# A change to a kernel

A Trainium2 kernel in raw Bass. Each change is traced through the code before it is run; then its result is given, and at the end why.

## The inputs

From the reference program:

~~~python
D_MODEL = 1024
BATCH = 1
SEQ = 128
DEPTH = 4
DEC_BATCH = 1
DEC_SEQ = 256
PAST_LEN = 128
GRID_W = 64
N_MIXERS = 3
N_A = (DEPTH + 2) // 3
N_B = (DEPTH + 1) // 3
N_C = DEPTH // 3
N_MOD = 9
D_FF = ((8 * D_MODEL // 3 + 127) // 128) * 128
EPS = 1e-6
H_A = D_MODEL // 128
DK_A = 128
DV_A = 128
INNER_A = H_A * DV_A
CONV_K = 5
CHUNK = 64
H_B = D_MODEL // 128
DH_B = 64
Q_BLOCK = 128
ROPE_BASE = 10000.0
POOL_WINDOWS = (2, 4, 8, 16)
POOL_GW = D_MODEL // 4
kernel_name = 'hybrid_diffusion_prefix_trunk_step'
F32 = jnp.float32
_drawn_inputs = setup_inputs
def setup_inputs(seed: int = 0) -> dict:
    key = jax.random.key(seed)
    ks = iter(jax.random.split(key, 40))
    D = D_MODEL
    def nrm(shape, s=1.0):
        return jax.random.normal(next(ks), shape, F32) * s
    inp = {}
    inp['x_prompt'] = nrm((BATCH, SEQ, D))
    inp['x_sample'] = nrm((DEC_BATCH, DEC_SEQ, D))
    inp['state_a'] = nrm((DEC_BATCH, N_A, 2, H_A, DK_A, DV_A), 0.1)
    inp['cache_k'] = nrm((DEC_BATCH, N_B, PAST_LEN, H_B, 2 * DH_B))
    inp['cache_v'] = nrm((DEC_BATCH, N_B, PAST_LEN, H_B, 2 * DH_B))
    inp['c'] = nrm((DEC_BATCH, D))
    inp['c_ctx'] = nrm((D,))
    inp['w_mod'] = nrm((DEPTH, D, N_MOD * D), 0.5 * D ** -0.5)
    inp['b_mod'] = nrm((DEPTH, N_MOD * D), 0.01)
    inp['norm_g'] = 1.0 + nrm((DEPTH, 3, D), 0.02)
    inp['ffn_wg'] = nrm((DEPTH, 2, D, D_FF), D ** -0.5)
    inp['ffn_wu'] = nrm((DEPTH, 2, D, D_FF), D ** -0.5)
    inp['ffn_wd'] = nrm((DEPTH, 2, D_FF, D), D_FF ** -0.5)
    inp['a_w_in'] = nrm((N_A, D, 4 * INNER_A + 4 * H_A), D ** -0.5)
    inp['a_conv'] = nrm((N_A, CONV_K, 3 * INNER_A), CONV_K ** -0.5)
    a_val = jax.random.uniform(next(ks), (N_A, 2, H_A), F32, minval=1.0, maxval=16.0)
    inp['a_A_log'] = jnp.log(a_val)
    dt = jnp.exp(jax.random.uniform(next(ks), (N_A, 2, H_A), F32,
                                    minval=math.log(1e-3), maxval=math.log(1e-1)))
    inp['a_dt_bias'] = dt + jnp.log(-jnp.expm1(-dt))
    inp['a_norm_g'] = 1.0 + nrm((N_A, DV_A), 0.02)
    inp['a_w_out'] = nrm((N_A, INNER_A, D), INNER_A ** -0.5)
    inp['b_w_qkv'] = nrm((N_B, D, 3 * H_B * 2 * DH_B), D ** -0.5)
    inp['b_lam'] = nrm((N_B, 4, DH_B), 0.1)
    inp['b_norm_g'] = 1.0 + nrm((N_B, 2 * DH_B), 0.02)
    inp['b_w_out'] = nrm((N_B, H_B * 2 * DH_B, D), (H_B * 2 * DH_B) ** -0.5)
    inp['c_w_pool'] = nrm((N_C, 4, POOL_GW, POOL_GW), POOL_GW ** -0.5)
    inp['c_scale'] = 1.0 + nrm((N_C, D), 0.02)
    inp['final_g'] = 1.0 + nrm((D,), 0.02)
    return inp
def setup_inputs(seed=0):
    import zlib
    import numpy as np
    out = dict(_drawn_inputs(seed))
    spreads = {}
    factors = {'a_norm_g': 8.0, 'b_norm_g': 92.78, 'c_scale': 138.377, 'final_g': 21.105}
    for name, (base, spread) in spreads.items():
        noise = np.random.default_rng([zlib.crc32(name.encode()), seed]).standard_normal(out[name].shape)
        drawn = base * np.exp(spread * noise) if base else spread * noise
        out[name] = __import__('jax').numpy.asarray(drawn.astype(out[name].dtype))
    for name, factor in factors.items():
        out[name] = (out[name] * factor).astype(out[name].dtype)
    return out
~~~

## The kernel

This version passes the check below. Parts that the changes do not touch are left out, as marked.

~~~python
import math
import numpy as np
import concourse.bass as bass
from concourse import mybir
from concourse.alu_op_type import AluOpType as ALU
F32 = mybir.dt.float32
F32R = mybir.dt.float32r
BF16 = mybir.dt.bfloat16
ACT = mybir.ActivationFunctionType
AX = mybir.AxisListType
P = 128
D = 1024
KT = D // P
# ... lines 14 to 19 stand in the diff
N_MOD = 9
EPS = 1e-6
HEADS = D // P
CONV = 5
PAST = 128
DH = 64
CHANNEL_SPANS = ((0, TP), (TP, T))
PART = KT * P
POOL_WINDOWS = (2, 4, 8, 16)
GROUP = 4
# ... lines 30 to 32 left out
BLK = 16
# ... lines 34 to 38 left out
MOD_ON_PE = (1, 3, 5, 7, 9)
# ... lines 40 to 56 left out
POOL_W = POOL_PAD + TP + POOL_PAD + TS + POOL_PAD
# ... lines 58 to 60 left out
PROBS = 4
# ... lines 62 to 72 left out
        self.name, self.units, self.last_parts, self.index = name, units, last_parts, index
# ... lines 74 to 76 left out
class Unit:
    def __init__(self, phase, k, body=0):
        n = phase.n0 + k
        self.phase, self.k = phase, k
        self.n = n + 2 * body
        self.slot = n % 2
        self.landed = 16 * (n // 2 + body + 1)
        self.local = k + 2 * body
        self.parts_before = phase.parts0 + 3 * (k + 2 * body)
        last = k == phase.units - 1
        self.parts = phase.last_parts if last else 3
        self.first_two = isinstance(self.n, int) and self.n < 2
    def split_count(self, q):
        return self.parts_before + q + 1
    def width(self, q):
        return KT * AB if self.phase.name == "a_in" and self.k == self.phase.units - 1 and q == 2 else PART
def build(nc, inp, out, stages=3 * DEPTH):
    phases = []
    for name, units, last, index in weight_phases():
# ... lines 96 to 98 left out
    phases = [ph for ph in phases if stage_of(ph) < stages]
    by_stage = {}
    for ph in phases:
        by_stage.setdefault(stage_of(ph), []).append(ph)
    def phase_of(n):
        return next(ph for ph in phases if ph.n0 <= n < ph.n0 + ph.units)
    def following(unit):
# ... lines 106 to 108 left out
        nxt = phase_of(n)
# ... lines 110 to 115 left out
        which = 2 if ph.name == "b_in" else q
# ... lines 117 to 122 left out
    def done(unit, q):
        return unit.n + 1 - (unit.phase.missing0 if q == 2 else 0)
# ... lines 125 to 143 left out
    def xT_base(r):
        return KT * (r - (r > 7))
    base = nc.sbuf_base + (-nc.sbuf_base) % 64
    top = [base]
    def place(name, shape, dtype=F32, at=None):
        size = int(np.prod(shape[1:])) * 4
        if at is None:
            at = top[0]
            top[0] += size + (-size) % 32
        assert at + size <= nc.sbuf_usable_end, (name, at + size, nc.sbuf_usable_end)
        return nc.alloc_sbuf_tensor_at(name, shape, dtype, offset=at)
    region_raw = top[0]
    raw = place("raw", [P, 2, 3, PART])
    region_m = top[0]
# ... lines 158 to 165 stand in the diff
    tri = place("tri", [P, 2, P])
    cond = place("cond", [P, 2, D])
    rope_tab = place("rope_tab", [P, 2, 2, DH])
    cols = place("cols", [P, COLS])
    rows = place("rows", [P, ROWS])
    modv = place("modv", [P, 2, N_MOD * KT, 2])
    scale_col = place("scale_col", [P, KT, 2])
    gate_col = place("gate_col", [P, KT, 2])
    sumsq = place("sumsq", [P, NT * HEADS])
    rstd = place("rstd", [P, NT * HEADS])
# ... lines 176 to 180 left out
    cond_cols = at_small[:, 48:48 + 2 * KT]
    lam_prod = place("lam_prod", [P, 2, DH])
    region_w = top[0]
    split_hi = place("split_hi", [P, 2, 3, PART], F32R)
    split_lo = place("split_lo", [P, 2, 3, PART], F32R)
    region_r = top[0]
# ... lines 187 to 192 stand in the diff
    hid_hi = place("hid_hi", [P, 2, T], F32R, at=region_r + 42 * KB)
    hid_lo = place("hid_lo", [P, 2, T], F32R, at=region_r + 45 * KB)
    final_row = place("final_row", [P, D], at=region_r)
    mod_junk = place("mod_junk", [P, D], at=region_r + 8 * KB)
    mod_at = [region_w + 8 * KB * i for i in range(6)] + [region_a + 8 * KB * i for i in range(4)]
    mod_first = [place(f"mod_first{i}", [P, MOD_TILES, D], at=at) for i, at in enumerate(mod_at)]
    dn_const = place("dn_const", [P, 11 * BLK * 4], at=region_m + 8 * KB)
# ... lines 200 to 229 left out
    rope_b = place("rope_b", [P, D], at=region_r + 48 * KB)
    qT = place("qT", [P, HEADS, T], at=region_w)
    kT = place("kT", [P, HEADS, T + PAST], at=region_w + 12 * KB)
    prob = place("prob", [P, PROBS, 2, T], at=region_w + 28 * KB)
    probT = place("probT", [P, 2, T], at=region_w + 40 * KB)
    hpad = place("hpad", [P, KT, POOL_W], at=region_r)
    pool_tmp = place("pool_tmp", [P, 3, POOL_W], at=region_r + 14 * KB)
    inv_count = place("inv_count", [P, 4, POOL_OUT], at=region_r + 36 * KB)
# ... lines 238 to 243 stand in the diff
    x_in = sem("x_in")
    cond_in, cond_ready = sem("cond_in"), sem("cond_ready")
    pool_init = sem("pool_init")
    raw_landed = [sem(f"raw_landed{i}") for i in range(2)]
    hi_ready, lo_ready = sem("hi_ready"), sem("lo_ready")
    part_done = [sem(f"part_done{q}") for q in range(3)]
    mod_landed = [sem(f"mod_landed{i}") for i in range(2)]
    mod_first_landed = [sem(f"mod_first_landed{i}") for i in range(len(mod_first))]
    mod_first_sum, mod_sum, mod_mm, mod_copied = (sem(n) for n in ("mod_first_sum", "mod_sum", "mod_mm", "mod_copied"))
    mask_in = sem("mask_in")
    scale_ready, diag_ready = sem("scale_ready"), sem("diag_ready")
    gate_mm, gate_ready = sem("gate_mm"), sem("gate_ready")
    res_prod, res_pool, res_dve = sem("res_prod"), sem("res_pool"), sem("res_dve")
# ... lines 257 to 262 stand in the diff
    oss_ready, orstd_ready, ohat_ready = sem("oss_ready"), sem("orstd_ready"), sem("ohat_ready")
    otr_ready, on_ready, ohi_ready, oT_ready = sem("otr_ready"), sem("on_ready"), sem("ohi_ready"), sem("oT_ready")
    osq_ready = sem("osq_ready")
# ... lines 266 to 283 left out
    hpad_zero, hpad_ready, count_in = sem("hpad_zero"), sem("hpad_ready"), sem("count_in")
    CONSTS = 5
    def f32(ap):
# ... lines 287 to 292 stand in the diff
        layer, which = divmod(r, 3)
        return MOD_UNITS * layer + (which + 1) * 3 * KT // MOD_TILES
    def mod_operand(m):
# ... lines 296 to 304 left out
    def mod_unit(eng, weights, landed, count, m, layer, unit):
        eng.wait_ge(landed, count)
        for i, (t, c) in enumerate(((0, 0), (1, 0), (0, 1), (1, 1))):
            if not (isinstance(m, int) and m == 0 and i == 0):
                eng.wait_ge(*mod_count(m, i))
            eng.scalar_tensor_tensor(mod_junk[:], weights[:, t], 1.0, cond[:, c], ALU.mult, ALU.mult,
                                     accum_out=mod_column(layer, unit, t, c)).then_inc(mod_count(m, 1)[0], 1)
# ... lines 312 to 323 left out
    CHUNK_OF = ((0, 0), (1, 2), (2, 1))
# ... lines 325 to 353 left out
    SM_X, SM_G, SM_GC, SM_TOTAL, SM_EG, SM_GLAST, SM_EKD, SM_NBEG, SM_BETA, SM_B, SM_ABS, SM_NSP = range(12)
# ... lines 355 to 369 left out
    def tail_index(layer):
        return layer - (layer > 2)
# ... lines 372 to 464 left out
    def _(pool):
# ... lines 466 to 508 left out
        def delta_net(layer):
# ... lines 510 to 561 left out
            for w in range(1, WAVES):
# ... lines 563 to 574 left out
                for j in range(4):
# ... lines 576 to 581 left out
                    else:
# ... lines 583 to 585 left out
                        pool.tensor_tensor(W_O[2][j], W_O[2][j], dn_o[:, CHUNK_OF[2][d], heads_of(quad)], ALU.add).then_inc(w_pool[j], 1)
# ... lines 587 to 593 left out
        for r in range(NORMS):
            kind = ("ffn", "abca"[r // 3], "ffn")[r % 3]
# ... lines 596 to 609 left out
        for t in range(NT):
            pool.wait_ge(y_ready, t + 1)
            dst = out["y_prompt"] if t == 0 else out["y_sample"][(t - 1) * P:t * P]
            pool.dma_start(dst, xhat[:, t]).then_inc(stored, 16)
    @block.scalar
    def _(act):
        steps = Steps(act, act_seq)
        def round_part(unit, q):
            if q >= unit.parts:
                return
            if q == 0:
                act.wait_ge(raw_landed[unit.slot], unit.landed)
            if not unit.first_two:
                which, count = release(unit, q)
                act.wait_ge(part_done[which], count)
            w = unit.width(q)
            act.activation(split_hi[:, unit.slot, q, 0:w], raw[:, unit.slot, q, 0:w], ACT.Copy).then_inc(hi_ready, 1)
# ... lines 627 to 630 left out
        act.activation(cond_cols, cond_cols, ACT.Silu).then_inc(cond_ready, 1)
        act.activation(cond[:], cond[:], ACT.Silu).then_inc(cond_ready, 1)
        act.wait_ge(x_in, 16 * NT)
        for t in range(NT):
            if t:
                act.wait_ge(sumsq_ready, t)
            act.activation(scratch[:].rearrange("p r c -> p (r c)")[:, 0:D], x[:, t], ACT.Square,
                           accum_out=sumsq[:, t:t + 1]).then_inc(sumsq_ready, 1)
        act.wait_ge(*mod_count(6))
        act.wait_ge(mod_mm, 3)
        act.wait_ge(consts_in, 16 * CONSTS)
        round_unit(Unit(phases[0], 0))
        def gate_rows(r):
# ... lines 644 to 657 stand in the diff
                act.wait_ge(tr_ready, KT * r + k + 1)
                if k >= 4 and not to_pad:
                    act.wait_ge(xT_ready, xT_base(r) + k - 3)
                if k == 0 and to_pad:
                    act.wait_ge(hpad_zero, 1)
                for c, (lo, hi) in enumerate(CHANNEL_SPANS):
                    pad = POOL_PAD * (c + 1)
                    dst = hpad[:, k, lo + pad:hi + pad] if to_pad else scratch[:, k % 4, lo:hi]
# ... lines 666 to 672 stand in the diff
                for u in range(2):
                    k = u if first else ph.units - 2 + u if last else u
                    unit = Unit(ph, k, 0 if first or last else b)
                    nxt = following(unit) if (last and u == 1) else Unit(ph, k + 1, 0 if first or last else b)
                    j = unit.local
                    par = u % 2
# ... lines 679 to 694 stand in the diff
        def proj_a(ph):
            a = ph.index // 3
            def copy_padded(i, w, unit, q):
                act.wait_ge(part_done[q], done(unit, q))
                if not (isinstance(i, int) and i < 2):
                    act.wait_ge(conv_step, CONV_STEPS * (24 * a + i - 1))
                for c, (lo, hi) in enumerate(CHANNEL_SPANS):
# ... lines 702 to 710 left out
                act.activation(scratch[:, 2 + w % 2, 0:CONV_OUT], scratch[:, w % 2, 0:CONV_OUT], ACT.Copy, scale=weight).then_inc(first_tap, 1)
            def silu(i, w):
                act.wait_ge(conv_step, CONV_STEPS * (24 * a + i + 1))
                for c, (lo, hi) in enumerate(CHANNEL_SPANS):
                    pad = 2 * CONV_PAD * c // 2
                    dst = qkvz[:, bass.ds(i, 1), lo:hi].rearrange("p o c -> p (o c)")
                    ins = act.activation(dst, scratch[:, 2 + w % 2, lo + pad:hi + pad], ACT.Silu)
                ins.then_inc(conv_silu, 1)
            def body(b, first):
                for u in range(2):
                    unit = Unit(ph, u, 0 if first else b)
                    nxt = Unit(ph, u + 1, 0 if first else b)
# ... lines 723 to 735 left out
            for k in range(8, ph.units):
                unit = Unit(ph, k)
                nxt = Unit(ph, k + 1) if k + 1 < ph.units else None
                for q in range(3):
# ... lines 740 to 744 left out
                    act.wait_ge(part_done[q], done(unit, q))
                    act.activation(qkvz[:, i], ps[PROJ_BANK[i % 3]][:, 0:T], ACT.Copy).then_inc(tile_used, 1)
                    for e in (2 * (i - 24), 2 * (i - 24) + 1):
# ... lines 748 to 752 left out
                        act.activation(row, row, ACT.Exp, scale=-0.5).then_inc(r_ready, 1)
            def turned_values(heads):
                for h in heads:
                    act.wait_ge(tokT_done, 16 * a + h + 1)
                    act.activation(dn_v[:, :, h], ps[2 + h % 2][:, 0:T].rearrange("p (c e) -> p c e", c=NT), ACT.Copy).then_inc(tok_v, 1)
# ... lines 758 to 764 left out
            act.activation(flat(SM_ABS), flat(SM_ABS), ACT.Ln, bias=ones[:, 0:1]).then_inc(ab_exp, 1)
# ... lines 766 to 768 left out
            act.activation(gcT[0:MAPS], ps[5][0:MAPS, 0:T].rearrange("p (i c) -> p i c", i=3), ACT.Copy).then_inc(gcT_copied, 1)
# ... lines 770 to 773 left out
        def delta_net(layer):
            a = layer // 3
            def decay(n, dst, c, d, quad, which):
                act.wait_ge(decay_mm, N_DECAY * a + n + 1)
                for h in range(GROUP):
                    bias = dn_small[:, which, c, d, GROUP * quad + h:GROUP * quad + h + 1]
# ... lines 780 to 799 left out
            for w in range(WAVES):
# ... lines 801 to 806 left out
                for j in range(4 if w else 0):
# ... lines 808 to 810 left out
                    for h in range(GROUP):
                        at = GROUP * quad + h
                        ins = act.activation(W_O[w][j][:, h], ps[4 + j][:, P * h:P * h + P], ACT.Copy,
                                             scale=dn_small[:, SM_EG, CHUNK_OF[w][d], d, at:at + 1])
# ... lines 815 to 822 left out
            for j in OUT_ORDER:
# ... lines 824 to 826 left out
                act.activation(sq_tmp[:, t, heads_of(quad)], dn_o[:, t, heads_of(quad)], ACT.Square).then_inc(o_sq, 1)
        def tail(layer, kind, out_ph):
            m = tail_index(layer)
            for t in range(0 if kind == "a" else NT):
                act.activation(sq_tmp[:, t], at_o[:, t], ACT.Square).then_inc(osq_ready, 1)
            round_unit(Unit(out_ph, 0))
            for h in range(HEADS):
# ... lines 834 to 836 left out
                else:
# ... lines 838 to 840 left out
                    act.activation(row, ps[6 + h % 2][:, 0:T], ACT.Copy, scale=at_small[:, AT_NORM:AT_NORM + 1]).then_inc(on_ready, 1)
                    act.wait_ge(on_ready, HEADS * layer + h + 1)
                act.activation(xT_hi[:, h], row, ACT.Copy).then_inc(ohi_ready, 1)
                if h in (1, 5):
                    round_unit(Unit(out_ph, 1 + h // 5))
            nxt = following(Unit(out_ph, out_ph.units - 1))
            if nxt:
                round_unit(nxt)
        def attention(ph):
# ... lines 850 to 853 left out
            for k in range(ph.units):
                unit = Unit(ph, k)
                for t in range(NT):
                    if k + 1 < ph.units:
                        round_part(Unit(ph, k + 1), t)
                    act.wait_ge(part_done[t], done(unit, t))
                    lo, end = 3 * P * k, 3 * P * (k + 1)
# ... lines 861 to 867 left out
            for h in range(HEADS):
                act.wait_ge(head_tr, 2 * h + 1)
                act.activation(qT[:, h], ps[h % 2][:, 0:T], ACT.Copy, scale=DH ** -0.5).then_inc(q_head, 1)
            items = NT * HEADS
            for i in range(items + 2):
                if i < items:
                    par, slot, keys = i % 2, i % PROBS, P if i % NT == 0 else T
# ... lines 875 to 882 left out
                if i >= 2:
                    j = i - 2
                    par, keys = j % 2, P if j % NT == 0 else T
# ... lines 886 to 888 left out
                    act.activation(probT[:, par, 0:keys], ps[4 * par + 2][:, 0:keys], ACT.Copy).then_inc(pT_copied, 1)
# ... lines 890 to 893 left out
        def pooling(ph):
            round_unit(following(Unit(ph, 0)))
            layer = ph.index
            for k in range(KT):
                act.wait_ge(on_ready, KT * layer + k + 1)
                act.activation(xT_hi[:, k], scratch[:, k % 4, 0:T], ACT.Copy).then_inc(ohi_ready, 1)
# ... lines 900 to 908 stand in the diff
                tail(r // 3, "a", phs[1])
            if kind == "b":
                attention(phs[0])
                tail(r // 3, "b", phs[1])
            if kind == "c":
                pooling(phs[0])
        norm(NORMS)
    @block.vector
    def _(dve):
        steps = Steps(dve, dve_seq)
        def rest_part(unit, q):
            if q >= unit.parts:
                return
            w = unit.width(q)
            dve.wait_ge(hi_ready, unit.split_count(q))
            dve.tensor_tensor(split_lo[:, unit.slot, q, 0:w], raw[:, unit.slot, q, 0:w],
                              f32(split_hi[:, unit.slot, q, 0:w]), ALU.subtract).then_inc(lo_ready, 1)
# ... lines 926 to 928 left out
        def vectors(r):
            par, v0 = vec_of(r)
# ... lines 931 to 935 left out
        def gates(r):
            if r:
                vectors(r)
            par, v0 = vec_of(r)
            gate = modv[:, par, v0 + 2 * KT:v0 + 3 * KT]
            if r % 3 != 1:
                steps.settle(dve.tensor_scalar(gate_col[:], gate, 0.5, None, ALU.mult))
            elif r == 7:
                cs = cols[:, COL_C_SCALE:COL_C_SCALE + KT].rearrange("p (k o) -> p k o", o=1).to_broadcast([P, KT, 2])
                steps.settle(dve.tensor_tensor(gate_col[:], gate, cs, ALU.mult))
            else:
                steps.settle(dve.tensor_copy(gate_col[:], gate))
            if r:
                dve.wait_ge(gate_mm, 4 * r)
            for c in range(2):
                i = ident[:].rearrange("p (o c) -> p o c", o=1).to_broadcast([P, KT, P])
                dve.tensor_tensor(diag[:, c], i, gate_col[:, :, c:c + 1].to_broadcast([P, KT, P]),
                                  ALU.mult).then_inc(diag_ready, 1)
        def scales(r):
            par, v0 = vec_of(r)
            steps.settle(dve.tensor_scalar(scale_col[:], modv[:, par, v0 + KT:v0 + 2 * KT], 1.0, None, ALU.add))
            g = cols[:, COL_NORM_G + KT * r:COL_NORM_G + KT * (r + 1)].rearrange("p (k o) -> p k o", o=1)
            dve.tensor_tensor(scale_col[:], scale_col[:], g.to_broadcast([P, KT, 2]), ALU.mult).then_inc(scale_ready, 1)
        def normalised_rows(r):
# ... lines 960 to 984 stand in the diff
            def body(b, first, last):
                if last and r + 1 < NORMS:
                    gates(r + 1)
                for u in range(2):
                    k = u if first else ph.units - 2 + u if last else u
                    body_of = 0 if first or last else b
                    unit = Unit(ph, k, body_of)
                    nxt = following(unit) if (last and u == 1) else Unit(ph, k + 1, body_of)
                    j = unit.local
# ... lines 994 to 1003 stand in the diff
                        rest_part(nxt, 2)
                    for step, m, slot, landed, layer in mod_steps(f, b, first, last):
                        if step == u:
                            mod_unit(dve, mod_raw[:, slot], mod_landed[slot], landed, m, layer, m - MOD_UNITS * layer)
            bodies(dve, FT // 2, body)
        def residual(r, last_unit):
            dve.wait_ge(gate_ready, 4 * r + 4)
            for i in range(2 * NT):
# ... lines 1012 to 1014 left out
                elif half == 0:
                    for q in range(last_unit.parts):
                        dve.wait_ge(part_done[q], done(last_unit, q))
                span = slice(512 * half, 512 * half + 512)
                dve.tensor_tensor(xhat[:, t, span], ps[i][:], gate_bc[:, min(t, 1), span], ALU.mult).then_inc(res_prod, 1)
            for half in range(2):
                span = slice(512 * half, 512 * half + 512)
                dve.wait_ge(res_prod, 6 * r + 2 * NT - 1 + half)
                dve.tensor_tensor(x[:, NT - 1, span], x[:, NT - 1, span], xhat[:, NT - 1, span], ALU.add).then_inc(res_dve, 1)
        def proj_a(ph):
            a = ph.index // 3
            def convolve(i, w):
                dve.wait_ge(first_tap, 24 * a + i + 1)
                for tap in range(1, CONV):
                    weight = cols[:, bass.ds(COL_CONV + 24 * CONV * a + CONV * i + tap, 1)]
                    for part, (lo, hi) in enumerate(CONV_PARTS):
                        src, dst = scratch[:, w % 2, lo + tap:hi + tap], scratch[:, 2 + w % 2, lo:hi]
                        if tap > 1:
                            dve.wait_ge(conv_step, CONV_STEPS * (24 * a + i) + len(CONV_PARTS) * (tap - 2) + part + 1)
                        dve.scalar_tensor_tensor(dst, src, weight, dst, ALU.mult, ALU.add).then_inc(conv_step, 1)
            def body(b, first):
                for u in range(2):
                    nxt = Unit(ph, u + 1, 0 if first else b)
# ... lines 1038 to 1044 left out
            def square(e):
                dve.wait_ge(conv_silu, 24 * a + (24 if e < 2 else e + 1))
                if e >= 2:
                    dve.wait_ge(ss_done, 16 * a + e - 1)
                dve.tensor_tensor(scratch[:, e % 2, 0:T], qkvz[:, e], qkvz[:, e], ALU.mult).then_inc(sq_ready, 1)
# ... lines 1050 to 1059 left out
            for k in range(8, ph.units):
                nxt = Unit(ph, k + 1) if k + 1 < ph.units else None
                if nxt is None:
                    dve.wait_ge(part_done[2], done(Unit(ph, k), 2))
# ... lines 1064 to 1203 left out
        def tail(layer, kind, out_ph):
# ... lines 1205 to 1230 left out
            nxt = following(Unit(out_ph, out_ph.units - 1))
            if nxt:
                rest_unit(nxt)
        def attention(ph):
# ... lines 1235 to 1252 left out
            for i in range(items + 3):
                if i < items:
                    par, slot, keys = i % 2, i % PROBS, P if i % NT == 0 else T
# ... lines 1256 to 1260 left out
                if 1 <= i <= items:
                    j = i - 1
                    slot, keys = j % PROBS, P if j % NT == 0 else T
# ... lines 1264 to 1270 left out
                    dve.scalar_tensor_tensor(p0, p1, second, p0, ALU.mult, ALU.add).then_inc(prob_done, 1)
# ... lines 1272 to 1275 left out
        def rotate():
            dve.wait_ge(qkv_copied, 6 * NT)
            groups = D // DH
            for t in range(1, NT):
                cos = rope_tab[:, t - 1, 0:1].to_broadcast([P, groups, DH])
                sin = rope_tab[:, t - 1, 1].rearrange("p (o b i f) -> p o b i f", o=1, b=2, i=2)
                for v in (at_q, at_k):
# ... lines 1283 to 1290 left out
                    dve.tensor_tensor(v[:, t], rope_a[:], rope_b[:], ALU.add).then_inc(roped, 1)
                    dve.wait_ge(roped, 2 * (t - 1) + (1 if v is at_q else 2))
        def pooling(ph):
            layer = ph.index
            dve.wait_ge(count_in, 16)
            def rest(k):
                dve.wait_ge(ohi_ready, KT * layer + k + 1)
                dve.tensor_tensor(xT_lo[:, k], scratch[:, k % 4, 0:T], f32(xT_hi[:, k]), ALU.subtract).then_inc(oT_ready, 1)
            for k in range(KT):
# ... lines 1300 to 1303 left out
                for _ in range(k // 2):
                    lo, hi = 2 * reach, POOL_W - 2 * reach
# ... lines 1306 to 1310 left out
                for c, (lo, hi) in enumerate(CHANNEL_SPANS):
                    gap = POOL_PAD * c
                    ins = dve.tensor_tensor(scratch[:, k % 4, lo:hi], mean[:, lo + gap:hi + gap],
                                            hpad[:, k, lo + gap + POOL_PAD:hi + gap + POOL_PAD], ALU.subtract)
# ... lines 1315 to 1318 left out
                    rest_unit(following(Unit(ph, 0)))
            rest(KT - 1)
        for m in MOD_ON_DVE:
# ... lines 1322 to 1342 stand in the diff
                tail(r // 3, "a", phs[1])
            if kind == "b":
                attention(phs[0])
                tail(r // 3, "b", phs[1])
            if kind == "c":
                pooling(phs[0])
            if r + 1 < NORMS and kind in "bc":
                gates(r + 1)
            residual(r, Unit(phs[-1], phs[-1].units - 1))
        dve.wait_ge(rstd_ready, NT * NORMS + NT)
        dve.wait_ge(count_in, 16 * (stages > 7) + 16)
        for t in range(NT):
            steps.settle(dve.tensor_scalar(xhat[:, t], x[:, t], rstd[:, t:t + 1], None, ALU.mult))
            dve.tensor_tensor(xhat[:, t], xhat[:, t], final_row[:], ALU.mult).then_inc(y_ready, 1)
    @block.tensor
    def _(pe):
        def three(out, w_hi, w_lo, a_hi, a_lo, start, stop, weights_stationary=True):
            pairs = ((w_hi, a_hi), (w_hi, a_lo), (w_lo, a_hi))
            for i, (w, a) in enumerate(pairs if weights_stationary else ((w_hi, a_hi), (w_lo, a_hi), (w_hi, a_lo))):
                lhsT, rhs = (w, a) if weights_stationary else (a, w)
                ins = pe.matmul(out, lhsT, rhs, start=start and i == 0, stop=stop and i == 2)
            return ins
        def gate_rows(r):
            pe.wait_ge(diag_ready, 2 * r + 2)
            for i in range(4):
                if r:
# ... lines 1369 to 1393 stand in the diff
                    for half in range(2):
                        c = slice(512 * half, 512 * half + 512)
                        tok = slice(t * P, (t + 1) * P)
                        ins = three(ps[2 * t + half][:], split_hi[:, unit.slot, 2, c], split_lo[:, unit.slot, 2, c],
                                    hid_hi[:, par, tok], hid_lo[:, par, tok], first, last, weights_stationary=False)
                    if last and t < NT - 1:
                        ins.then_inc(sub_done, 1)
                ins.then_inc(part_done[2], 1)
            def body(b, first, last):
                for u in range(2):
                    k = u if first else ph.units - 2 + u if last else u
                    body_of = 0 if first or last else b
# ... lines 1406 to 1428 stand in the diff
                    if last and u == 1:
                        down(unit, u, s0 + j + 1, False, True)
            bodies(pe, FT // 2, body)
        def proj_a(ph):
            a = ph.index // 3
            xb = xT_base(3 * ph.index + 1)
            def tile(i, w, unit, q):
# ... lines 1436 to 1438 left out
                for k in range(KT):
                    if isinstance(i, int) and i == 0:
                        pe.wait_ge(xT_ready, xb + k + 1)
# ... lines 1442 to 1444 left out
                ins.then_inc(part_done[q], 1)
# ... lines 1446 to 1454 left out
            for k in range(8, ph.units):
                unit = Unit(ph, k)
                for q in (2, 0, 1) if k == ph.units - 1 else range(3):
                    i = 3 * k + q
                    if i < 4 * HEADS:
                        tile(i, i, unit, q)
                        for e in (2 * (i - 24), 2 * (i - 24) + 1):
# ... lines 1462 to 1464 left out
                            pe.matmul(ps[e % 2][:, 0:T], ones[:], scratch[:, e % 2, 0:T], start=True, stop=True).then_inc(ss_done, 1)
# ... lines 1466 to 1476 left out
                    ins.then_inc(part_done[2], 1)
# ... lines 1478 to 1485 left out
        def turn_tokens(a, tiles):
            for h in tiles:
# ... lines 1488 to 1493 left out
                at, bank = (16 + h, 2 + h % 2) if h < HEADS else (h, 2 + h % 4)
# ... lines 1495 to 1497 left out
        def delta_net(layer):
# ... lines 1499 to 1518 left out
            def exponents(n, which, mask):
                c, quad = MAP_ORDER[n % (2 * N_MAP) // 2]
                d, bank = n % 2, 2 + n % 4
# ... lines 1522 to 1587 left out
                def turn(j):
                    for h in range(GROUP):
                        ins = pe.transpose(ps[4 + j][:, h * P:(h + 1) * P], W_C[w][j][:, h], ident[:])
                    ins.then_inc(w_mm[j], 1)
# ... lines 1592 to 1641 left out
            def turn(h):
                if o is dn_o and h % GROUP == 0:
                    pe.wait_ge(o_scaled, 4 * (layer // 3) + 3 + h // GROUP)
                if h >= 2:
                    pe.wait_ge(on_ready, HEADS * layer + h - 1)
                for t in range(NT):
                    ins = pe.transpose(ps[6 + h % 2][:, t * P:(t + 1) * P], o[:, t, h], ident[:])
                ins.then_inc(otr_ready, 1)
# ... lines 1650 to 1666 left out
        def attention(ph):
            xb = xT_base(3 * ph.index + 1)
            for k in range(ph.units):
                unit = Unit(ph, k)
                pe.wait_ge(lo_ready, unit.split_count(2))
                for t in range(NT):
# ... lines 1673 to 1675 left out
                    for kk in range(KT):
                        if k == 0 and t == 0:
                            pe.wait_ge(xT_ready, xb + kk + 1)
# ... lines 1679 to 1682 left out
                    ins.then_inc(part_done[t], 1)
# ... lines 1684 to 1700 left out
            for i in range(items + 3):
                if i < items:
                    h, t, par = i // NT, i % NT, i % 2
# ... lines 1704 to 1711 left out
                if 2 <= i < items + 2:
                    j = i - 2
                    par, tiles = j % 2, 1 if j % NT == 0 else NT
# ... lines 1715 to 1720 left out
                if i >= 3:
                    j = i - 3
                    h, t, par = j // NT, j % NT, j % 2
# ... lines 1724 to 1731 left out
        def pooling(ph):
            pe.wait_ge(hpad_ready, KT)
            unit = Unit(ph, 0)
            for g in range(4):
                q, side = g // 2, g % 2
                pe.wait_ge(lo_ready, unit.split_count(q))
                pe.wait_ge(oT_ready, oT_base(ph.index) + 2 * g + 2)
# ... lines 1739 to 1745 left out
                if side:
                    ins.then_inc(part_done[q], 1)
        pe.wait_ge(cond_ready, 1)
        for i, m in enumerate(MOD_ON_PE):
            weights, landed, count = mod_operand(m)
            w = weights.rearrange("p t c -> p (t c)")
            pe.wait_ge(landed, count)
# ... lines 1753 to 1759 stand in the diff
        pe.wait_ge(pool_init, 1)
# ... lines 1761 to 1769 stand in the diff
                tail(r // 3, phs[1], dn_o)
            if kind == "b":
                attention(phs[0])
                tail(r // 3, phs[1], at_o)
            if kind == "c":
                pooling(phs[0])
# ... lines 1776 to 1798 left out
        for lo, n in ((0, TP), (TP + POOL_PAD, TS)):
# ... lines 1800 to 1804 left out
def lay_out(a):
# ... lines 1806 to 1809 left out
    ffn = []
# ... lines 1811 to 1858 left out
~~~

## The check

Each version is built for the chip and then run in the instruction-level simulator with its race detector on. The run must end, and the outputs must be finite and agree with the reference within bounds. A version can fail by a data race, a semaphore race, a deadlock, NaN or inf, wrong values, a read of memory that it has not written, or a refusal by the build. The simulator fills memory that was never written with NaN and refuses most reads of bytes that still belong to an earlier tile.

## Change 1, to the kernel above

~~~diff
--- before.py
+++ after.py
@@ -14,6 +14,7 @@
 DEPTH = 4
 TP, TS = 128, 256
 T = TP + TS
+TC = T + 2
 NT = T // P
 D_FF = 2816
 FT = D_FF // P
@@ -158,8 +159,9 @@
     mod_raw = place("mod_raw", [P, 2, MOD_TILES, D])
     x = place("x", [P, NT, D])
     region_a = top[0]
-    xT_hi = place("xT_hi", [P, KT, T], F32R)
-    xT_lo = place("xT_lo", [P, KT, T], F32R)
+    xS_hi = place("xS_hi", [P, KT, TC], F32R)
+    xS_lo = place("xS_lo", [P, KT, TC], F32R)
+    xT_hi, xT_lo = xS_hi[:, :, 0:T], xS_lo[:, :, 0:T]
     gate_bc = place("gate_bc", [P, 2, D])
     ident = place("ident", [P, P])
     ones = place("ones", [P, P])
@@ -187,6 +189,10 @@
     KB = 1024
     scratch = place("scratch", [P, 4, SCRATCH_W], at=region_r + 48 * KB)
     diag = place("diag", [P, 2, KT, P], at=region_r)
+    up_n = place("up_n", [P, 2, TC], at=region_r + 12 * KB)
+    gate_n = place("gate_n", [P, 2, TC], at=region_r + 12 * KB + 3104)
+    rstd_bc = place("rstd_bc", [P, TC], at=region_r + 12 * KB + 6208)
+    rstd_diag = place("rstd_diag", [P, NT, P], at=region_r + 12 * KB + 7776)
     xhat = place("xhat", [P, NT, D], at=region_r + 24 * KB)
     silu_g = place("silu_g", [P, 2, T], at=region_r + 36 * KB)
     hidden = place("hidden", [P, 2, T], at=region_r + 39 * KB)
@@ -238,6 +244,8 @@
     ps = [nc.alloc_psum_tensor(f"bank{i}", [P, 512], F32) for i in range(8)]
     BANK_GATE, BANK_UP = 6, 7
     NORM_BANK = (6, 7, 4, 5, 0, 1, 2, 3)
+    FFN_NORM_BANK = (6, 7, 0, 1, 2, 3, 4, 5)
+    BANK_RSTD, BANK_MOD = 4, 5
     PROJ_BANK = (6, 7, 5)
     sem = nc.alloc_semaphore
     consts_in = sem("consts_in")
@@ -257,6 +265,9 @@
     sumsq_ready, rstd_ready, xhat_ready = sem("sumsq_ready"), sem("rstd_ready"), sem("xhat_ready")
     sub_done, first_tap = sem("sub_done"), sem("first_tap")
     tr_ready, xn_ready, xT_ready = sem("tr_ready"), sem("xn_ready"), sem("xT_ready")
+    tr_first, hi_first, hi_rest = sem("tr_first"), sem("hi_first"), sem("hi_rest")
+    rdiag_ready, rstd_mm, rstd_copied = sem("rdiag_ready"), sem("rstd_mm"), sem("rstd_copied")
+    bc_ones, shift_hi, gate_norm, up_norm = sem("bc_ones"), sem("shift_hi"), sem("gate_norm"), sem("up_norm")
     silu_done, prod_done, hid_hi_done, hid_done = (sem(s) for s in ("silu_done", "prod_done", "hid_hi_done", "hid_done"))
     dve_seq, act_seq, pool_seq = sem("dve_seq"), sem("act_seq"), sem("pool_seq")
     y_ready, stored = sem("y_ready"), sem("stored")
@@ -287,6 +298,8 @@
         return ap.bitcast(F32)
     def vec_of(r):
         return r // 3 % 2, 3 * KT * (r % 3)
+    def xn_base(r):
+        return KT * tail_index(r // 3)
     def added(r, t):
         return (res_pool, 4 * r + 2 * t + 2) if t < NT - 1 else (res_dve, 2 * r + 2)
     def mod_needed(r):
@@ -644,14 +657,28 @@
             for i in range(4):
                 act.wait_ge(gate_mm, 4 * r + i + 1)
                 act.activation(gate_bc[:, i // 2, (i % 2) * 512:(i % 2) * 512 + 512], ps[i][:], ACT.Copy).then_inc(gate_ready, 1)
+        def square(r, t):
+            act.wait_ge(*added(r - 1, t))
+            act.activation(xhat[:, t], x[:, t], ACT.Square, accum_out=sumsq[:, t:t + 1]).then_inc(sumsq_ready, 1)
+        def ffn_norm(r, f):
+            if r:
+                square(r, 0)
+            act.wait_ge(scale_ready, r + 1)
+            for k in range(KT):
+                act.wait_ge(tr_first, KT * f + k + 1)
+                act.activation(xT_hi[:, k, 0:TP], ps[FFN_NORM_BANK[k]][:, 0:TP], ACT.Copy, scale=scale_col[:, k, 0:1]).then_inc(hi_first, 1)
+            for k in range(KT):
+                act.wait_ge(tr_ready, KT * r + k + 1)
+                act.activation(xT_hi[:, k, TP:T], ps[FFN_NORM_BANK[k]][:, TP:T], ACT.Copy, scale=scale_col[:, k, 1:2]).then_inc(hi_rest, 1)
+            if r:
+                square(r, 1)
+                square(r, 2)
         def norm(r, to_pad=False):
-            for t in range(NT if r else 0):
-                act.wait_ge(*added(r - 1, t))
-                act.activation(xhat[:, t], x[:, t], ACT.Square, accum_out=sumsq[:, t:t + 1]).then_inc(sumsq_ready, 1)
+            for t in range(NT):
+                square(r, t)
             if r == NORMS:
                 return
-            if r:
-                gate_rows(r)
+            gate_rows(r)
             par, v0 = vec_of(r)
             act.wait_ge(scale_ready, r + 1)
             for k in range(KT):
@@ -666,7 +693,7 @@
                     ins = act.activation(dst, ps[NORM_BANK[k]][:, lo:hi], ACT.Identity,
                                          bias=modv[:, par, v0 + k, c:c + 1], scale=scale_col[:, k, c:c + 1])
                 ins.then_inc(hpad_ready if to_pad else xn_ready, 1)
-        def ffn(ph):
+        def ffn(ph, r):
             f = ph.index
             s0 = FT * f
             def body(b, first, last):
@@ -679,16 +706,21 @@
                     if nxt:
                         round_part(nxt, 0)
                         round_part(nxt, 1)
-                    act.wait_ge(part_done[0], done(unit, 0))
+                    if first and u == 0:
+                        act.wait_ge(rstd_mm, f + 1)
+                        act.activation(rstd_bc[:, 0:T], ps[BANK_RSTD][:, 0:T], ACT.Copy).then_inc(rstd_copied, 1)
+                    act.wait_ge(gate_norm, s0 + j + 1)
                     if not (first and f == 0):
                         act.wait_ge(prod_done, s0 + j - 1)
-                    act.activation(silu_g[:, par], ps[BANK_GATE][:, 0:T], ACT.Silu).then_inc(silu_done, 1)
+                    for c, (lo, hi) in enumerate(CHANNEL_SPANS):
+                        ins = act.activation(silu_g[:, par, lo:hi], gate_n[:, par, lo:hi], ACT.Silu, bias=gate_n[:, par, T + c:T + c + 1])
+                    ins.then_inc(silu_done, 1)
                     act.wait_ge(prod_done, s0 + j + 1)
                     if not (first):
                         act.wait_ge(part_done[2], done(unit, 2) - 2)
                     act.activation(hid_hi[:, par], hidden[:, par], ACT.Copy).then_inc(hid_hi_done, 1)
-                    if first and u == 0 and f == 0:
-                        gate_rows(0)
+                    if first and u == 0:
+                        gate_rows(r)
                     if nxt:
                         round_part(nxt, 2)
             bodies(act, FT // 2, body)
@@ -900,9 +932,11 @@
         for r in range(NORMS):
             phs = by_stage[r]
             kind = phs[0].name[0]
-            norm(r, to_pad=kind == "c")
             if kind == "f":
-                ffn(phs[0])
+                ffn_norm(r, phs[0].index)
+                ffn(phs[0], r)
+            else:
+                norm(r, to_pad=kind == "c")
             if kind == "a":
                 proj_a(phs[0])
                 delta_net(r // 3)
@@ -960,25 +994,42 @@
             for t in range(NT):
                 dve.wait_ge(rstd_ready, NT * r + t + 1)
                 dve.tensor_scalar(xhat[:, t], x[:, t], rstd[:, t:t + 1], None, ALU.mult).then_inc(xhat_ready, 1)
+        def ffn_norm(r, f):
+            par, v0 = vec_of(r)
+            unit = Unit(by_stage[r][0], 0)
+            shift = modv[:, par, v0:v0 + KT]
+            dve.tensor_copy(xS_hi[:, :, T:TC], shift).then_inc(shift_hi, 1)
+            dve.tensor_copy(rstd_bc[:, T:TC], ones[:, 0:2]).then_inc(bc_ones, 1)
+            dve.wait_ge(shift_hi, f + 1)
+            dve.tensor_tensor(xS_lo[:, :, T:TC], shift, f32(xS_hi[:, :, T:TC]), ALU.subtract)
+            if r == 0:
+                rest_part(unit, 0)
+            for c, (lo, hi) in enumerate(CHANNEL_SPANS):
+                for k in range(KT):
+                    if r == 0 and c and k == KT // 2:
+                        rest_part(unit, 1)
+                    dve.wait_ge(hi_rest if c else hi_first, KT * f + k + 1)
+                    ins = dve.scalar_tensor_tensor(xT_lo[:, k, lo:hi], ps[FFN_NORM_BANK[k]][:, lo:hi], scale_col[:, k, c:c + 1],
+                                                   f32(xT_hi[:, k, lo:hi]), ALU.mult, ALU.subtract)
+                    if c:
+                        ins.then_inc(xT_ready, 1)
+            if r == 0 or by_stage[r - 1][0].name == "ffn":
+                rest_part(unit, 2)
+            for t in range(NT):
+                dve.wait_ge(rstd_ready, NT * r + t + 1)
+                dve.tensor_scalar(rstd_diag[:, t], ident[:], rstd[:, t:t + 1], None, ALU.mult).then_inc(rdiag_ready, 1)
+            if r == 0:
+                gates(0)
         def norm(r, to_pad=False):
-            if r == 0:
-                rest_part(Unit(phases[0], 0), 0)
-            else:
-                normalised_rows(r)
-                if by_stage[r - 1][0].name == "ffn":
-                    rest_part(Unit(by_stage[r][0], 0), 2)
+            normalised_rows(r)
+            rest_part(Unit(by_stage[r][0], 0), 2)
             if to_pad:
                 return
             for k in range(KT):
-                if r == 0 and k == KT // 2:
-                    rest_part(Unit(phases[0], 0), 1)
-                dve.wait_ge(xn_ready, xT_base(r) + k + 1)
+                dve.wait_ge(xn_ready, xn_base(r) + k + 1)
                 row = scratch[:, k % 4, 0:T]
                 steps.settle(dve.tensor_copy(xT_hi[:, k], row))
                 dve.tensor_tensor(xT_lo[:, k], row, f32(xT_hi[:, k]), ALU.subtract).then_inc(xT_ready, 1)
-            if r == 0:
-                rest_part(Unit(phases[0], 0), 2)
-                gates(0)
         def ffn(ph, r):
             f = ph.index
             s0 = FT * f
@@ -994,10 +1045,21 @@
                     par = u % 2
                     if nxt:
                         rest_part(nxt, 0)
+                    if first and u == 0:
+                        dve.wait_ge(rstd_copied, f + 1)
+                        dve.wait_ge(bc_ones, f + 1)
+                    dve.wait_ge(part_done[0], done(unit, 0))
+                    dve.tensor_tensor(gate_n[:, par], ps[BANK_GATE][:, 0:TC], rstd_bc[:], ALU.mult).then_inc(gate_norm, 1)
+                    if nxt:
                         rest_part(nxt, 1)
                     dve.wait_ge(part_done[1], done(unit, 1))
+                    dve.tensor_tensor(up_n[:, par], ps[BANK_UP][:, 0:TC], rstd_bc[:], ALU.mult).then_inc(up_norm, 1)
+                    dve.wait_ge(up_norm, s0 + j + 1)
                     dve.wait_ge(silu_done, s0 + j + 1)
-                    dve.tensor_tensor(hidden[:, par], silu_g[:, par], ps[BANK_UP][:, 0:T], ALU.mult).then_inc(prod_done, 1)
+                    for c, (lo, hi) in enumerate(CHANNEL_SPANS):
+                        ins = dve.scalar_tensor_tensor(hidden[:, par, lo:hi], up_n[:, par, lo:hi], up_n[:, par, T + c:T + c + 1],
+                                                       silu_g[:, par, lo:hi], ALU.add, ALU.mult)
+                    ins.then_inc(prod_done, 1)
                     dve.wait_ge(hid_hi_done, s0 + j + 1)
                     dve.tensor_tensor(hid_lo[:, par], hidden[:, par], f32(hid_hi[:, par]), ALU.subtract).then_inc(hid_done, 1)
                     if nxt and not (last and u == 1):
@@ -1322,21 +1384,21 @@
             if m == 0:
                 dve.wait_ge(cond_ready, 2)
             mod_unit(dve, *mod_operand(m), m, 0, m)
-            if m == MOD_ON_PE[-1] - 1:
-                normalised_rows(0)
         dve.wait_ge(consts_in, 16 * CONSTS)
         dve.wait_ge(mod_mm, len(MOD_ON_PE))
         of_pe = modv[:, 0].rearrange("p (u w) c -> p u (w c)", w=2 * MOD_TILES)[:, 0:len(MOD_ON_PE), 2 * MOD_TILES:4 * MOD_TILES]
-        dve.tensor_copy(of_pe, ps[3][:, 0:4 * len(MOD_ON_PE)].rearrange("p (u w) -> p u w", w=4)).then_inc(mod_copied, 1)
+        dve.tensor_copy(of_pe, ps[BANK_MOD][:, 0:4 * len(MOD_ON_PE)].rearrange("p (u w) -> p u w", w=4)).then_inc(mod_copied, 1)
         dve.wait_ge(mod_copied, 1)
         vectors(0)
         for r in range(NORMS):
             phs = by_stage[r]
             kind = phs[0].name[0]
             scales(r)
-            norm(r, to_pad=kind == "c")
             if kind == "f":
+                ffn_norm(r, phs[0].index)
                 ffn(phs[0], r)
+            else:
+                norm(r, to_pad=kind == "c")
             if kind == "a":
                 proj_a(phs[0])
                 delta_net(r // 3)
@@ -1369,25 +1431,54 @@
                     pe.wait_ge(res_prod, 6 * (r - 1) + i + 1)
                 d = diag[:, i // 2].rearrange("p k c -> p (k c)")
                 pe.matmul(ps[i][:], ones[:], d[:, (i % 2) * 512:(i % 2) * 512 + 512], start=True, stop=True).then_inc(gate_mm, 1)
+        def ffn_norm(r, f):
+            def turn(t, k):
+                return pe.transpose(ps[FFN_NORM_BANK[k]][:, t * P:(t + 1) * P], x[:, t, k * P:(k + 1) * P], ident[:])
+            early = range(KT - 2) if r else range(KT - 1)
+            if r == 0:
+                pe.wait_ge(x_in, 16 * NT)
+            for t in range(NT - 1):
+                if r:
+                    pe.wait_ge(*added(r - 1, t))
+                for k in early:
+                    if r and t == 0 and k >= 2:
+                        pe.wait_ge(res_prod, 6 * (r - 1) + k - 1)
+                    ins = turn(t, k)
+                    if t == 0:
+                        ins.then_inc(tr_first, 1)
+            if r == 0:
+                for k in early:
+                    turn(NT - 1, k).then_inc(tr_ready, 1)
+            for k in range(len(early), KT):
+                if r:
+                    pe.wait_ge(res_prod, 6 * (r - 1) + k - 1)
+                else:
+                    pe.wait_ge(mod_copied, 1)
+                turn(0, k).then_inc(tr_first, 1)
+                turn(1, k)
+            if r:
+                pe.wait_ge(*added(r - 1, NT - 1))
+            for k in range(0 if r else len(early), KT):
+                turn(NT - 1, k).then_inc(tr_ready, 1)
+        def rstd_rows(f):
+            pe.wait_ge(rdiag_ready, NT * (f + 1))
+            pe.matmul(ps[BANK_RSTD][:, 0:T], ones[:], rstd_diag[:].rearrange("p t c -> p (t c)"), start=True, stop=True).then_inc(rstd_mm, 1)
         def norm(r):
-            if r:
-                gate_rows(r)
+            gate_rows(r)
             for first in (0, KT // 2):
-                if first and r:
+                if first:
                     pe.wait_ge(gate_ready, 4 * r + 4)
-                if first and r == 0:
-                    pe.wait_ge(mod_copied, 1)
                 for t in range(NT):
                     if not first:
-                        pe.wait_ge(xhat_ready, NT * r + t + 1)
+                        pe.wait_ge(xhat_ready, NT * (r // 3) + t + 1)
                     for k in range(first, first + KT // 2):
                         ins = pe.transpose(ps[NORM_BANK[k]][:, t * P:(t + 1) * P], xhat[:, t, k * P:(k + 1) * P], ident[:])
                         if t == NT - 1:
                             ins.then_inc(tr_ready, 1)
-        def ffn(ph):
+        def ffn(ph, r):
             f = ph.index
             s0 = FT * f
-            xb = xT_base(3 * (f // 2) + 2 * (f % 2))
+            xb = xT_base(r)
             def down(unit, par, count, first, last):
                 pe.wait_ge(hid_done, count)
                 for t in range(NT):
@@ -1406,23 +1497,25 @@
                     unit = Unit(ph, k, body_of)
                     j = unit.local
                     if not (first and u == 0):
-                        pe.wait_ge(silu_done, s0 + j)
+                        pe.wait_ge(gate_norm, s0 + j)
                     for q, bank in ((0, BANK_GATE), (1, BANK_UP)):
                         pe.wait_ge(lo_ready, unit.split_count(q))
                         if q == 1 and not (first and u == 0 and f == 0):
-                            pe.wait_ge(prod_done, s0 + j)
+                            pe.wait_ge(up_norm, s0 + j)
                         for kk in range(KT):
                             if first and u == 0 and q == 0:
                                 pe.wait_ge(xT_ready, xb + kk + 1)
                             w = slice(kk * P, (kk + 1) * P)
-                            ins = three(ps[bank][:, 0:T], split_hi[:, unit.slot, q, w], split_lo[:, unit.slot, q, w],
-                                        xT_hi[:, kk], xT_lo[:, kk], kk == 0, kk == KT - 1)
+                            ins = three(ps[bank][:, 0:TC], split_hi[:, unit.slot, q, w], split_lo[:, unit.slot, q, w],
+                                        xS_hi[:, kk], xS_lo[:, kk], kk == 0, kk == KT - 1)
                         ins.then_inc(part_done[q], 1)
                     if first and u == 0:
-                        if f == 0:
-                            gate_rows(0)
-                            pe.wait_ge(gate_ready, 4)
+                        rstd_rows(f)
+                        gate_rows(r)
                         continue
+                    if first:
+                        pe.wait_ge(rstd_copied, f + 1)
+                        pe.wait_ge(gate_ready, 4 * r + 4)
                     before = Unit(ph, k - 1, body_of)
                     pe.wait_ge(lo_ready, before.split_count(2))
                     down(before, (u - 1) % 2, s0 + j, first and u == 1, False)
@@ -1753,7 +1846,7 @@
             for t in range(MOD_TILES):
                 for k in range(KT):
                     at = MOD_TILES * P * k + P * t
-                    ins = pe.matmul(ps[3][:, 4 * i + 2 * t:4 * i + 2 * t + 2], w[:, at:at + P], cond_cols[:, 2 * k:2 * k + 2],
+                    ins = pe.matmul(ps[BANK_MOD][:, 4 * i + 2 * t:4 * i + 2 * t + 2], w[:, at:at + P], cond_cols[:, 2 * k:2 * k + 2],
                                     start=k == 0, stop=k == KT - 1)
             ins.then_inc(mod_mm, 1)
         pe.wait_ge(consts_in, 16 * CONSTS)
@@ -1761,9 +1854,11 @@
         for r in range(NORMS):
             phs = by_stage[r]
             kind = phs[0].name[0]
-            norm(r)
             if kind == "f":
-                ffn(phs[0])
+                ffn_norm(r, phs[0].index)
+                ffn(phs[0], r)
+            else:
+                norm(r)
             if kind == "a":
                 proj_a(phs[0])
                 delta_net(r // 3)
~~~

### Trace

1. The diff, in order:
- `TC = T + 2` = 386.
- `xS_hi`/`xS_lo` [P, 8, 386] replace the two xT tensors, which become slices.
- `up_n`, `gate_n`, `rstd_bc` and `rstd_diag` go in region_r at 12 KB and up.
- New bank maps: `FFN_NORM_BANK`, `BANK_RSTD` 4, `BANK_MOD` 5.
- Ten new semaphores, and `xn_base`.
- ACT gets `square` and `ffn_norm`; SiLU now reads `gate_n`; `gate_rows(r)` moves into every ffn.
- DVE gets `ffn_norm`, products with `rstd_bc`, and `hidden` by ADD then MULT.
- DVE loses `normalised_rows(0)`.
- PE transposes raw `x` per token tile, adds `rstd_rows`, and runs gate and up matmuls 386 wide.

2. Space. Each xS row is 8*386*4 = 12352 bytes, so the shared part grows by 128 bytes. The mod_first tiles in region_a cover 32768 bytes, while xS and gate_bc take 32896, so `ident` stays outside. From 12 KB the new buffers end at 3088, 6192, 7752 and 9312, so none overlap. The last end, 21600, is below xhat at 24576. diag ends at 8 KB and mod_junk at 12 KB.

3. Is the algebra right? Columns 384 and 385 hold the shift, with hi and residual both written. The matmul gives W·(scale·x) and W·shift. `rstd_bc` is rstd per token and 1 in the last two columns. SiLU adds `gate_n[:, par, T + c]` as bias, and the up side adds its own column before multiplying. This equals the old normalisation. 386 fp32 fit one 512-column bank.

4. Do the counts agree? `tr_ready`: r = 0 has 7 early plus k = 7, and r > 0 has 8, so KT*r holds. `tr_first`, `hi_first` and `hi_rest` gain 8 per f. `xT_ready` gains 8 on the c = 1 pass. `xhat_ready` now advances only at r = 1, 4, 7, 10, and PE waits NT*(r//3)+t+1: 1..3, 4..6 and so on. `xn_base` gives 0, 8, 16 for layers 0, 1, 3; layer 2 uses `hpad_ready`.

5. Is there a cycle at the first unit? PE does gate and up on `xT_ready`, then waits `rdiag_ready` 3(f+1). DVE supplies that once `rstd_ready` follows the three ACT squares. ACT waits `rstd_mm`, DVE waits `rstd_copied`, and PE at u = 1 waits `gate_norm` s0+1. `gate_rows(r)` needs `diag_ready` 2r+2, supplied at r = 0 by `gates(0)` before the ffn. Between ffn stages `gates(r+1)` runs in the last body and waits `gate_mm` 4(r+1), which this stage's PE gate_rows posted at its first unit. No cycle among printed lines.

6. SBUF reuse. `gate_n[par]` is rewritten two units later, and DVE has meanwhile waited `silu_done` of the unit between. `up_n` is read after `up_norm` s0+j+1. `silu_g` is guarded by `prod_done` s0+j-1. The ones columns are awaited by `bc_ones`. The pool-stage hpad may overlap up_n; the hpad clearing wait is left out, as are the prefetches into this area. Nothing printed shows a fault.

7. PSUM reuse from the previous stage, r > 0. Banks 0..5 wait `res_prod` 6(r-1)+k-1, the product of bank k-2. Bank 4 gets rstd_rows after all eight `xT_ready`. `down` enters banks 0..5 after `rstd_copied` and `gate_ready` 4r+4. At r = 0, bank 5 waits `mod_copied`. The old contents are protected.

8. PSUM within ffn_norm: can two engines be in one bank? For r > 0, PE writes `turn(0, k)` for k = 0..5 and posts `tr_first`. It then waits only `added(r - 1, 1)` and writes `turn(1, k)`, columns 128:256 of the same banks. ACT, released by `tr_first` KT*f+k+1, reads `ps[FFN_NORM_BANK[k]][:, 0:TP]`. No line makes PE wait for `hi_first`, and none makes ACT wait for tile 1. Bank 6, k = 0: ACT read of 0:128 beside PE write of 128:256, all quadrants, unordered.

9. Is tile 1 held back some other way? `added(r-1, 1)` comes from Pool's residual adds, which do not depend on ACT's copies. For k = 6 and 7 the case is tighter: `turn(0, k).then_inc(tr_first, 1)` is followed at once by `turn(1, k)` into the same bank. ACT's read for k = 7 is released while that write is next in the queue. At r = 0, k = 7 does the same with bank 5, although ACT may still be on earlier k.

10. DVE beside the others. DVE's c = 0 pass waits `hi_first` and reads `ps[...][:, 0:128]`. PE writes `turn(2, k)` into that bank after `added(r-1, 2)` alone. ACT, released by `tr_ready`, reads columns 128:384 there too. ACT does not wait for DVE, so ACT and DVE reads of one bank are also unordered. In the earlier norm, `tr_ready` was posted only at the last tile and ACT alone read the bank.

11. Does this count? The columns are disjoint, so the bytes never clash and values in program terms are right. The Trainium skill's PSUM page says, however, that two engines on one bank and quadrant collide even at disjoint columns, reads against reads included, and asks for guards by bank. The check names a bank conflict among data races. Whether the detector judges by bank or by bytes is not visible in the printed code.

12. Weighing. Counts, waits for old contents, algebra and space close. The one open place is the unordered sharing of each normalisation bank by PE, ACT and DVE, met at the first ffn and again at every later one. If conflicts are judged by bank, a race should be reported there; if only by bytes, the version should pass. The forecast leans to the bank conflict, with real room for a pass.

Verdict before the run: it fails with a data race (chance of passing: 46 in 100).

### Result

The version failed with a data race.

~~~text
RaceCondition: Single-core race (core 0)
READ(ones_56) without proper synchronization with prior op WRITE(ones_56) which is Pool instruction #13, but this READ is only synchronized with Pool instructions through #4.
Prior Instruction I-895 :  PL Memset out=[dt.float32@ones_56_set:[[128, 128], [1, 128]]] mode=Const constant=1065353216 
Current Instruction I-5170 : DVE TensorCopy out=[dt.float32@rstd_bc_79_set+384:[[386, 128], [1, 2]]] in=[dt.float32@ones_56_set:[[128, 128], [1, 2]]]  update:S[bc_ones]++1
~~~

## Trying a fix

The message sets a DVE read of `ones` against Pool's Memset of it, Pool instruction #13; DVE is ordered after Pool only through #4. The reader writes `rstd_bc_79` from column 384, so it is the added `dve.tensor_copy(rstd_bc[:, T:TC], ones[:, 0:2])`, at r = 0. PE waits `pool_init`; DVE would first inherit that order from `hi_first`, through ACT and PE's `tr_first`, and its first such wait comes after this copy. `bc_ones` orders the copy's output, not its input. A repair must order the Memset before the read or drop the read. Dropping it needs no guess about what `pool_init` covers: DVE can write the constant 1.0 itself. The `ident` reads in `rstd_diag` and `gates(0)` already follow the `hi_first` waits.

~~~diff
--- before.py
+++ after.py
@@ -1000,5 +1000,5 @@
             shift = modv[:, par, v0:v0 + KT]
             dve.tensor_copy(xS_hi[:, :, T:TC], shift).then_inc(shift_hi, 1)
-            dve.tensor_copy(rstd_bc[:, T:TC], ones[:, 0:2]).then_inc(bc_ones, 1)
+            dve.memset(rstd_bc[:, T:TC], 1.0).then_inc(bc_ones, 1)
             dve.wait_ge(shift_hi, f + 1)
             dve.tensor_tensor(xS_lo[:, :, T:TC], shift, f32(xS_hi[:, :, T:TC]), ALU.subtract)
~~~

The memset writes the same two columns with the same value and keeps the `bc_ones` count, so the early read of `ones` is gone and no new wait can deadlock. Space is unchanged. What remains is what the first fault may have hidden: the unordered PE, ACT and DVE accesses to one normalisation bank in steps 8 to 10, and left-out users of the area beyond 12 KB. Those make the outcome close to even. Chance of passing: 52 in 100.

The patched version failed with a data race.

~~~text
PsumBankConflict: PSUM bank conflict (core 0): Activation READ(bank6) and the earlier PE WRITE(bank6) both use PSUM bank 6, partitions 0-31, and nothing orders them: the earlier instruction is PE instruction #95 and engine Activation is only synchronized with PE instructions through #81. Two engines may not access one 2048-byte PSUM bank within the same 32-partition quadrant at the same time, reads included and whether or not their bytes overlap (here partitions 0-127 on PE and 0-127 on Activation): the bank is one single-ported RAM per partition and the hardware does not arbitrate. On trn2 the NEFF runs to completion and NRT reports TRAINIUM_NC_ERROR_TYPE_PSUM_COLLISION (NRT_EXEC_COMPLETED_WITH_ERR, code 1004), a colliding read can return corrupted data and a colliding Activation or DVE write is mostly dropped; measured for every pairing of a PE write, an Activation read or write and a DVE read or write in one block, clean across quadrants and across banks. Order the two with a semaphore wait, or put them on different banks. (neuron-cc's scheduler fences such pairs, in a pass concou
~~~

### A second try, on top of the first

The first fault is gone; the bank sharing of steps 8 to 10 now shows. The five `MOD_ON_PE` units, at two tiles of eight matmuls each, issue 80 PE instructions. At r = 0, `turn(0, 0)` is then #81, tiles 0 and 1 with seven turns each end at #94, and #95 is `turn(2, 0)` into bank 6. ACT's wait on `tr_first` orders it through #81 only, and it reads bank 6. Each bank needs one order: all PE turns, then ACT's two reads, then DVE's two. `tr_ready` is posted on each bank's last turn and `hi_rest` on ACT's last read, so the two early waits move to them. Mending only ACT would leave DVE's first pass, released by `hi_first`, beside ACT's second read.

~~~diff
--- before.py
+++ after.py
@@ -666,5 +666,5 @@
             act.wait_ge(scale_ready, r + 1)
             for k in range(KT):
-                act.wait_ge(tr_first, KT * f + k + 1)
+                act.wait_ge(tr_ready, KT * r + k + 1)
                 act.activation(xT_hi[:, k, 0:TP], ps[FFN_NORM_BANK[k]][:, 0:TP], ACT.Copy, scale=scale_col[:, k, 0:1]).then_inc(hi_first, 1)
             for k in range(KT):
@@ -1009,5 +1009,5 @@
                     if r == 0 and c and k == KT // 2:
                         rest_part(unit, 1)
-                    dve.wait_ge(hi_rest if c else hi_first, KT * f + k + 1)
+                    dve.wait_ge(hi_rest, KT * f + k + 1)
                     ins = dve.scalar_tensor_tensor(xT_lo[:, k, lo:hi], ps[FFN_NORM_BANK[k]][:, lo:hi], scale_col[:, k, c:c + 1],
                                                    f32(xT_hi[:, k, lo:hi]), ALU.mult, ALU.subtract)
~~~

Both counts already exist, and ACT's second loop waited for the same `tr_ready` values before `square(r, 1)`, so PE's turns depend on nothing that is newly delayed and no cycle arises. Bank 6 is rewritten by the gate matmuls only after `xT_ready`, and banks 7 and 0 to 5 after all eight. `tr_first` and `hi_first` keep increments that nobody awaits. The risk left is a fault in later stages or in left-out users of the new buffers' area. Chance of passing: 72 in 100.

The patched version passed the check.

The run confirms both orders on each normalisation bank and the constant written by DVE in place of the read of `ones`; no chip ran it. The patch cures both faults. It gives up the early reads of the first token tile: ACT's now wait for the bank's last turn, and DVE's for ACT's last read of the bank. `tr_first` and `hi_first` are left without a waiter. The no-cycle argument guessed at Pool's left-out adds; the clean run agrees.

## Why change 1 failed

For `ones`, the deciding rule is in the Trainium skill's overview: engines run independently and only semaphores order them. `bc_ones` counts the copy's own completion and so orders only accesses that come after the copy. In the passing kernel, the printed lines show no DVE read of `ones` this early, and PE's use stands behind `pe.wait_ge(pool_init, 1)`. A chip has the same hazard: wrong ones would corrupt both shift columns.

For the banks, the rule is the one that step 11 takes from the Trainium skill's PSUM page: one order per bank and quadrant, disjoint columns or not. Before the change, `tr_ready` stood behind the last tile's turn into a bank, and of that bank's readers only ACT followed. On a chip a collision ends in an error status and can corrupt what is read.

The trace in hindsight. The forecast of a data race was right, but the first stop was a fault that the trace had missed: steps 8 to 10 and 12 rest it on PSUM banks, while the first message names SBUF `ones`.

Step 6 is false: "Nothing printed shows a fault". Its "The ones columns are awaited by `bc_ones`" covers the copy's output; its source had no wait. Step 12 is false: "The one open place is the unordered sharing"; the `ones` read was open too.

Step 11 is false where it says "The check names a bank conflict among data races": the check as printed names a data race and a semaphore race, and no bank conflict. Its doubt is settled by the first try's run: the detector judges by bank.

That run bears out the unordered sharing between PE and ACT; it stopped before any pair with DVE, so those of step 10 rest on the code and the rule. The patched version orders both. Step 10's "after `added(r-1, 2)` alone" holds only for r > 0. The pair reported is at r = 0, where `turn(2, 0)` follows the earlier turns with no further wait; for r = 0 step 9 names only k = 7.

Step 9's claim about Pool's adds rests on left-out lines.

To carry over. When a change makes an engine read a constant set up by another engine, check that the setup is ordered before that engine's first read, for instance by a wait on the setup's semaphore or through a chain of waits that starts from it; a semaphore on the copy's output does not order the setup of its source before the copy. When two engines share a PSUM bank, order their accesses by bank and 32-partition quadrant, not by column.
